# A change to a kernel

A Trainium2 kernel in Tile for eight cores. Each change is traced through the code before it is run; then its result is given, and at the end why.

## The inputs

From the reference program:

~~~python
D_MODEL = 1024
BATCH = 1
SEQ = 512
DEPTH = 2
CHUNK = 64
N_META = 16
SSM_GROUP = 16
SSM_GROUPS = D_MODEL // SSM_GROUP
SSM_STATE = 64
SSM_DT_MIN = 1e-3
SSM_DT_MAX = 1e-1
N_HEADS = 16
N_KV_HEADS = 4
HEAD_DIM = 64
Q_PER_KV = N_HEADS // N_KV_HEADS
WINDOW = 128
WINDOW_CHUNKS = WINDOW // CHUNK
QKV_DIM = (N_HEADS + 2 * N_KV_HEADS) * HEAD_DIM
D_FF = -(-8 * D_MODEL // (3 * 256)) * 256
RMS_EPS = 1e-5
NEG_INF = -1e30
kernel_name = "interleaved_s5_swa_sink_hybrid"
_drawn_inputs = setup_float32
def setup_float32(seed: int = 0) -> dict:
    key = jax.random.key(0)
    ks = jax.random.split(key, 24)
    n_ssm = (DEPTH + 1) // 2
    n_att = DEPTH // 2
    f32 = jnp.float32
    nrm = lambda k, shape, s: jax.random.normal(k, shape, f32) * s
    n_idx = jnp.arange(SSM_STATE, dtype=f32)
    return {
        "x": nrm(ks[0], (BATCH, SEQ, D_MODEL), 1.0),
        "meta_tokens": nrm(ks[1], (N_META, D_MODEL), 1.0),
        "ln_mix": 1.0 + nrm(ks[2], (DEPTH, D_MODEL), 0.02),
        "ln_ffn": 1.0 + nrm(ks[3], (DEPTH, D_MODEL), 0.02),
        "ssm_lam_re": -0.5 + nrm(ks[4], (n_ssm, SSM_GROUPS, SSM_STATE), 0.01),
        "ssm_lam_im": math.pi * n_idx[None, None, :] + nrm(ks[5], (n_ssm, SSM_GROUPS, SSM_STATE), 0.01),
        "ssm_log_dt": jax.random.uniform(ks[6], (n_ssm, SSM_GROUPS), f32,
                                         minval=math.log(SSM_DT_MIN), maxval=math.log(SSM_DT_MAX)),
        "ssm_b_re": nrm(ks[7], (n_ssm, SSM_GROUPS, SSM_STATE, SSM_GROUP), (2 * SSM_GROUP) ** -0.5),
        "ssm_b_im": nrm(ks[8], (n_ssm, SSM_GROUPS, SSM_STATE, SSM_GROUP), (2 * SSM_GROUP) ** -0.5),
        "ssm_c_re": nrm(ks[9], (n_ssm, SSM_GROUPS, SSM_GROUP, SSM_STATE), SSM_STATE ** -0.5),
        "ssm_c_im": nrm(ks[10], (n_ssm, SSM_GROUPS, SSM_GROUP, SSM_STATE), SSM_STATE ** -0.5),
        "ssm_d": nrm(ks[11], (n_ssm, D_MODEL), 1.0),
        "ssm_w_glu_a": nrm(ks[12], (n_ssm, D_MODEL, D_MODEL), D_MODEL ** -0.5),
        "ssm_w_glu_b": nrm(ks[13], (n_ssm, D_MODEL, D_MODEL), D_MODEL ** -0.5),
        "attn_w_qkv": nrm(ks[14], (n_att, D_MODEL, QKV_DIM), D_MODEL ** -0.5),
        "attn_b_qkv": nrm(ks[15], (n_att, QKV_DIM), 0.02),
        "attn_sinks": nrm(ks[16], (n_att, N_HEADS), 0.5),
        "attn_w_o": nrm(ks[17], (n_att, N_HEADS * HEAD_DIM, D_MODEL), (N_HEADS * HEAD_DIM) ** -0.5),
        "attn_b_o": nrm(ks[18], (n_att, D_MODEL), 0.02),
        "ffn_w_gate": nrm(ks[19], (DEPTH, D_MODEL, D_FF), D_MODEL ** -0.5),
        "ffn_w_up": nrm(ks[20], (DEPTH, D_MODEL, D_FF), D_MODEL ** -0.5),
        "ffn_w_down": nrm(ks[21], (DEPTH, D_FF, D_MODEL), D_FF ** -0.5),
        "ln_f": 1.0 + nrm(ks[22], (D_MODEL,), 0.02),
    }
def setup_float32(seed=0):
    import zlib
    import numpy as np
    out = dict(_drawn_inputs(seed))
    spreads = {}
    factors = {'ln_mix': 5.061,
     'ln_ffn': 2.93,
     'ssm_lam_re': 64.0,
     'attn_b_qkv': 2.863,
     'attn_sinks': 64.0,
     'attn_b_o': 19.821,
     'ln_f': 7.964}
    for name, (base, spread) in spreads.items():
        noise = np.random.default_rng([zlib.crc32(name.encode()), seed]).standard_normal(out[name].shape)
        drawn = base * np.exp(spread * noise) if base else spread * noise
        out[name] = __import__('jax').numpy.asarray(drawn.astype(out[name].dtype))
    for name, factor in factors.items():
        out[name] = (out[name] * factor).astype(out[name].dtype)
    return out
def setup_inputs():
    return {k: jnp.asarray(v).astype(jnp.bfloat16) for k, v in setup_float32(0).items()}
~~~

## The kernel

This version passes the check below. Parts that the changes do not touch are left out, as marked.

~~~python
import math
import concourse.bass as bass
from concourse import mybir
ALL = ("core_a", "core_b", "hbm")
G8 = [list(range(8))]
BF = mybir.dt.bfloat16
F32 = mybir.dt.float32
HF = mybir.dt.float16
AF = mybir.ActivationFunctionType
OP = mybir.AluOpType
AX = mybir.AxisListType
D = 1024
T = 8
NCH = 66
TOK = ((0, 144), (144, 128), (272, 128), (400, 128))
DF = 352
EPS = 1e-5
MAGIC = 12582912.0
NS = 3
class Bank:
    def __init__(self, shape, dt, name):
        self.shape, self.dt, self.name, self.t = shape, dt, name, None
    def __call__(self):
        return self.t
class Eng:
    last = None
    def __init__(self, e):
        self.e = e
    def __getattr__(self, name):
        f = getattr(self.e, name)
        def call(*a, **k):
            Eng.last = f(*a, **k)
            return Eng.last
        return call
class Op:
    pass
class Sched:
    LAT = 0.13
    ENGS = ("IN", "PE", "ACT", "DVE", "POOL", "SP")
    def __init__(self, psp):
        self.psp, self.ops, self.writer, self.readers, self.m = psp, [], {}, {}, 0
    def __call__(self, eng, cost, outs, ins, fn, dma=0.0):
        op = Op()
        op.eng, op.cost, op.fn, op.dma, op.m, op.seq = eng, cost, fn, dma, self.m, len(self.ops)
        op.deps, op.users, op.banks, op.outk = set(), [], [], [getattr(k, 'name', k) for k in outs]
        for k in ins:
            if k in self.writer:
                op.deps.add(self.writer[k])
            self.readers.setdefault(k, []).append(op)
        for k in outs:
            if k in self.writer:
# ... lines 52 to 56 left out
        for d in op.deps:
            d.users.append(op)
        for k in list(outs) + list(ins):
            b = k[0] if isinstance(k, tuple) else k
            if isinstance(b, Bank) and b not in op.banks:
                op.banks.append(b)
        self.ops.append(op)
    def plan(self, prio, spare, ahead):
        left, bank, of_m = {}, {}, {}
        avail = {e: [] for e in self.ENGS}
        for op in self.ops:
            op.n, op.ready = len(op.deps), 0.0
            of_m[op.m] = of_m.get(op.m, 0) + 1
            for b in op.banks:
                left[b] = left.get(b, 0) + 1
            if op.n == 0:
                avail[op.eng].append(op)
        free_at = {i: 0.0 for i in range(8)}
        eng_free = {e: 0.0 for e in self.ENGS}
        dma_free = end = 0.0
        work = {}
        order = []
        while len(order) < len(self.ops):
            lead = min(m for m, c in of_m.items() if c)
            best = None
# ... lines 82 to 134 left out
    def emit(self):
        if PLAN:
            return self.replay()
        for op in reversed(self.ops):
            op.tail = op.cost + op.dma + max((u.tail + self.LAT for u in op.users), default=0.0)
        best = None
        for w in (0.0, 4.0, 8.0, 12.0, 16.0, 24.0, 40.0, 100.0):
            for spare in (0, 2):
                for ahead in (0.0, 0.4, 0.8):
                    r = self.plan(lambda op: w * op.m - op.tail, spare, ahead)
                    if r and (best is None or r[0] < best[0]):
                        best = r + ((w, spare, ahead),)
        end, order, bank, how = best
        end, order, bank = self.plan(lambda op: how[0] * op.m - op.tail, how[1], how[2])
        Sched.last = order
        Sched.bankmap = bank
        done, loads, pool = [], [], None
        for op in order:
            for b in op.banks:
                if b.t is None:
                    b.t = self.psp.tile(b.shape, b.dt, name=b.name, tag=f"bank{bank[b]}")
            Eng.last = None
            op.ins = op.fn()
            if op.eng != "POOL":
                op.ins = Eng.last
            if op.eng == "POOL" and op.ins is not None:
                if pool is not None:
                    self.hold(op.ins, pool)
                pool = op.ins
            if op.eng == "SP":
                gate = [d for d in done if d.end <= op.start]
                if gate:
                    self.hold(op.ins, max(gate, key=lambda d: d.end).ins)
                if op.dma > 0.1:
                    if len(loads) >= 3:
                        self.hold(op.ins, loads[-3])
                    loads.append(op.ins)
            elif op.eng in ("PE", "ACT", "DVE") and op.ins is not None:
                done.append(op)
    def replay(self):
# ... lines 175 to 182 left out
        for op in Sched.last:
            for b in op.banks:
                if b.t is None:
                    b.t = self.psp.tile(b.shape, b.dt, name=b.name, tag=f"bank{banks[ids[b]]}")
# ... lines 187 to 201 left out
PLAN = None
# ... lines 203 to 225 left out
PARTS = ((0, 34), (34, 32))
def bc(ap, axis, n):
    ap = ap.unsqueeze(axis)
    shape = list(ap.shape)
    shape[axis] = n
    return ap.to_broadcast(shape)
def kernel(tc, ins, outs):
    nc = tc.nc
    from contextlib import ExitStack
    with ExitStack() as st:
        sb = st.enter_context(tc.sbuf_pool(name="sb", bufs=1))
        ps = st.enter_context(tc.psum_pool(name="ps", bufs=1))
        build(tc, nc, ins, outs[0], sb, ps)
def build(tc, nc, ins, out, sb, psp):
    pe, ve, ac, po, sy = (Eng(e) for e in (nc.tensor, nc.vector, nc.scalar, nc.gpsimd, nc.sync))
    def S(shape, dt, name):
        return sb.tile(shape, dt, name=name)
    def X(shape, dt, name, tag):
        return sb.tile(shape, dt, name=name, tag=tag)
    def tt(eng, o, a, b, op):
        return eng.tensor_tensor(out=o, in0=a, in1=b, op=op)
    def ts(eng, o, a, s1, s2, op0, op1=OP.bypass):
        return eng.tensor_scalar(out=o, in0=a, scalar1=s1, scalar2=s2, op0=op0, op1=op1)
    def stt(o, a, s, b, op0, op1):
        return ve.scalar_tensor_tensor(out=o, in0=a, scalar=s, in1=b, op0=op0, op1=op1)
    def act(o, i, f, **k):
        return ac.activation(out=o, in_=i, func=f, **k)
    def mm(o, l, r, start, stop):
        return pe.matmul(o, l, r, start=start, stop=stop)
# ... lines 255 to 261 left out
    AGP = "R p f -> S p R f"
# ... lines 263 to 317 left out
    JT = S([128, 128], BF, "JT")
# ... lines 319 to 333 left out
    def hold(dma, ins):
        tc.add_manual_dep(dma.ins, ins.ins.name, mybir.DependencyInfo(mybir.DependencyClass.Sync, mybir.DependencyReason.DATA),
                          reason="paces the loads between the exchanges")
    o = Sched(psp)
    o.hold = hold
    cnt = [0]
    def Bk(shape, dt, name):
        cnt[0] += 1
        return Bank(shape, dt, f"{name}_{cnt[0]}")
# ... lines 343 to 348 left out
    def mms(out, pairs, ncol, outs, ins):
        def go():
            ps_, o_ = pairs(), out()
            for i, (l, r) in enumerate(ps_):
                last = mm(o_, l, r, i == 0, i == len(ps_) - 1)
            return last
        o("PE", ncol, outs, ins, go)
    def table(name, cost=1.28):
        o("ACT", cost, ["tab"], [], lambda: ac.preload_act_table_set(name))
    for k_, t_ in (("lam", 3.0), ("ldt", 2.8), ("xs", 4.2), ("sp", 4.4), ("tab", 2.0), ("braw", 5.0), ("rows", 6.5), ("craw", 6.0)):
        o("IN", t_, [k_], [], lambda: None)
    after = []
    def load(key, dma, dst, src, cost=0.5):
        o("SP", cost, [key], list(after), lambda: sy.dma_start(out=dst, in_=src), dma=dma)
    def load_rows(key, dst, src, dma, step=4):
        for k0 in range(0, 8, step):
            load((key, k0), dma * step / 8, dst[:, k0:k0 + step, 0:src.shape[2]], src[:, k0:k0 + step])
# ... lines 366 to 369 left out
    def load_cols():
        for i, nm, l in ((0, "ln_ffn", 0), (1, "ln_mix", 1), (2, "ln_ffn", 1)):
            load(("cols", i), 0.06, cols[:, i:i + 1], col(ins[nm][l]))
        load(("cols", 3), 0.06, cols[:, 3:4], bqkv[bass.ds(pid * 128, 128)])
        for j in range(2):
            h = slice(64 * j, 64 * j + 64)
            load(("cols", 4, j), 0.06, cols[h, 4:5], bqkv[bass.ds(kvo + 1024 + 256 * j, 64)])
            load(("cols", 7, j), 0.06, cols[h, 7:8], ins["attn_sinks"][0:1, j:j + 1].to_broadcast([64, 1]))
        load(("cols", 6), 0.06, cols[:, 6:7], col(ins["attn_b_o"][0]))
    colkeys = [("cols", i) for i in (0, 1, 2, 3, 6)] + [("cols", i, j) for i in (4, 7) for j in range(2)]
    def load_gu(l):
        for i, nm in enumerate(("ffn_w_gate", "ffn_w_up")):
            load_rows(("wgu", l, i), wgu[l][:, i], kp(ins[nm][l]), 2.17)
    def load_dn(l):
        for i in range(2):
            load(("wdn", l, i), 0.8, wdn[l][:, i], ins["ffn_w_down"][l, 128 * i:128 * i + 128])
        load(("wdn", l, 2), 0.6, wdn[l][0:96, 2], ins["ffn_w_down"][l, 256:352])
    def loads0():
        after[:] = ["sp"]
        load_rows(("wglu", 1), wglu[:, 1], kp(ins["ssm_w_glu_b"][0]), 1.46)
        load_cols()
    def loads1():
        after[:] = ["ss0g"]
        load_rows(("wglu", 0), wglu[:, 0], kp(ins["ssm_w_glu_a"][0]), 1.46)
        load_gu(0)
        load_dn(0)
    def loads2():
        after[:] = [("GG", NC - 1)]
        load_rows("wq", wq[:], wqkv[:, :, bass.ds(pid * 128, 128)], 1.46)
        for j in range(2):
            load_rows(("wkv", j), wkv[:, :, j], wqkv[:, :, bass.ds(kvo + 1024 + 256 * j, 64)], 0.73)
        load_rows("wo", wo[:], kp(ins["attn_w_o"][0]), 1.46)
        load_gu(1)
        load_dn(1)
        load("lnf", 0.2, lnf[:], ins["ln_f"][:].partition_broadcast(32))
    NM = len(TOK)
    NT = [n for _, n in TOK]
    M0 = [16 if t == 0 else 0 for t, _ in TOK]
    NR = [n - z for n, z in zip(NT, M0)]
    CH = PARTS
    NC = len(CH)
    part_of = [max(i for i, (c, _) in enumerate(CH) if 8 * c <= t) for t, _ in TOK]
    TRIG = "silu_and_others"
    LNEXP = "natural_log_exp_and_others"
    GELU = "gelu_apprx_tanh_and_others"
# ... lines 415 to 426 left out
    def ltr():
        for i in range(2):
            pe.transpose(plam()[:, i], lam[:, i], wide[0:8, 0:8])
    o("PE", 0.15, [plam], ["lam"], ltr)
    o("ACT", 0.1, ["dtt"], ["ldt", "tab"], lambda: act(dtt[:], ldt[:], AF.Exp))
    o("DVE", 0.08, ["lre"], [plam], lambda: ts(ve, lre[:], plam()[:, 0], -1e-4, None, OP.min))
    o("DVE", 0.08, ["lim"], [plam], lambda: ve.tensor_copy(lim[:], plam()[:, 1]))
    o("DVE", 0.08, ["a1"], ["lre", "dtt"], lambda: tt(ve, a1[:], lre[:], dtt[:], OP.mult))
    o("DVE", 0.08, ["f1"], ["lim", "dtt"], lambda: stt(f1[:], lim[:], 1.0 / (2 * math.pi), dtt[:], OP.mult, OP.mult))
    o("DVE", 0.2, ["am"], ["a1"], lambda: tt(ve, am[:], bc(a1[:], 2, 17), bc(kt[:], 1, 8), OP.mult))
    o("ACT", 0.2, ["mag"], ["am", "tab"], lambda: act(mag[:], am[:], AF.Exp))
    o("DVE", 0.2, ["ph"], ["f1"], lambda: tt(ve, ph[:], bc(f1[:], 2, 17), bc(kt[:], 1, 8), OP.mult))
    o("DVE", 0.14, ["rr"], ["ph"], lambda: ts(ve, rr[:], ph[:], MAGIC, -MAGIC, OP.add, OP.add))
    o("DVE", 0.2, ["ph"], ["ph", "rr"], lambda: tt(ve, ph[:], ph[:], rr[:], OP.subtract))
    table(TRIG)
    o("ACT", 0.2, ["sn0"], ["ph", "tab"], lambda: act(sn0[:], ph[:], AF.Sin, scale=6.283185))
    o("DVE", 0.22, ["rr"], ["ph"], lambda: stt(rr[:], ph[:], -1.0, ph[:], OP.mult, OP.max))
    o("ACT", 0.2, ["cs0"], ["rr", "tab"], lambda: act(cs0[:], rr[:], AF.Sin, scale=-6.283185, bias=halfpi[:]))
    xT = Bk([128, 8, NCH], BF, "xT")
    xg = X([NCH, 8, T, 16], BF, "xg", "X10")
    xv = xs[:].rearrange("c t (g p) -> c g t p", g=8)
    for h in range(2):
        o("DVE", 0.21, [("xg", h)], ["xs"], lambda h=h: ve.tensor_copy(xg[:, 4 * h:4 * h + 4], xv[:, 4 * h:4 * h + 4]))
    def xtr(h):
        for g in range(4 * h, 4 * h + 4):
            pe.transpose(xT()[:, g], xg[:, g].rearrange("c t p -> c (t p)"), wide[0:NCH, 0:NCH])
    for h in range(2):
        o("PE", 0.25, [(xT, h)], [("xg", h)], lambda h=h: xtr(h))
    sq = S([128, 8, NCH], BF, "sq")
    o("ACT", cA(528), ["sq"], [(xT, 0), (xT, 1)], lambda: act(sq[:], xT()[:], AF.Square))
    pss = Bk([8, NCH], F32, "pss")
    mms(lambda: pss()[:], lambda: [(blk[:], sq[:, g]) for g in range(8)], 0.35, [pss], ["sq"])
    ss0 = S([8, NCH], F32, "ss0")
    o("ACT", 0.15, ["ss0"], [pss], lambda: ac.copy(ss0[:], pss()[:]))
    ss0g = S([64, NCH], F32, "ss0g")
    def ssx():
        with tc.collective(replica_groups=G8, shared_outs=[ss0g[:]], sems=1, stream="s0_0") as cc:
            inc = cc.remote_dma_broadcast_einops(ss0g[:], ss0[:], remote_sem=cc.sems[0], repeat="R p f -> S (R p) f")
            cc.wait_inc(cc.sems[0], inc, acquire=[ss0g[:]])
    o("POOL", 0.15, ["ss0g"], ["ss0"], ssx, dma=0.4)
    loads0()
    loads1()
    V8 = lambda name: S([128, 8], F32, name)
    den, t0, qre, qim = (V8(n_) for n_ in ("den", "t0", "qre", "qim"))
    def qs():
        tt(ve, den[:], lre[:], lre[:], OP.mult)
        tt(ve, t0[:], lim[:], lim[:], OP.mult)
        tt(ve, den[:], den[:], t0[:], OP.add)
        ve.reciprocal(den[:], den[:])
        tt(ve, qre[:], lre[:], den[:], OP.mult)
        tt(ve, qim[:], lim[:], den[:], OP.mult)
    o("DVE", 0.9, ["q"], ["lre", "lim"], qs)
    LL = S([128, 2, 8, 17], F32, "LL")
# ... lines 480 to 484 left out
    def ffun():
        qr, qi = (bc(bc(q_[:], 2, 8), 1, 2) for q_ in (qre, qim))
        tt(ve, dif[:], LL[:, :, :, 0:8], LL[:, :, :, 1:9], OP.subtract)
        tt(ve, P1[:], dif[:], qr, OP.mult)
        tt(ve, P2[:], dif[:], qi, OP.mult)
        tt(ve, Fre[:], P1[:, 0], P2[:, 1], OP.add)
        tt(ve, Fim[:], P1[:, 1], P2[:, 0], OP.subtract)
    o("DVE", 1.1, ["F"], ["q", "Lre", "Lim"], ffun)
    gain = rows[:, 0].rearrange("p (g c) -> p g c", g=8)
    BA = S([128, 8, 16], F32, "BA")
    BB = S([128, 8, 16], F32, "BB")
# ... lines 496 to 500 left out
    CA = S([128, 8, 16], F32, "CA")
    CB = S([128, 8, 16], F32, "CB")
    C16 = S([128, 8, 16], HF, "C16")
    def ctr():
        for i in range(2):
            pe.transpose(pc()[:, i], craw[:, 2 * i:2 * i + 2].rearrange("p a n -> p (a n)"), ident)
    o("PE", 0.15, [pc], ["craw"], ctr)
    o("DVE", 0.2, ["CA"], [pc], lambda: ts(ve, CA[:], pc()[:, 0].rearrange("p (g c) -> p g c", g=8), nsgn[:], None, OP.mult))
    o("DVE", 0.2, ["CB"], [pc], lambda: ts(ve, CB[:], pc()[:, 1].rearrange("p (g c) -> p g c", g=8), -1.0, None, OP.mult))
    o("ACT", 0.2, ["C16"], ["CA"], lambda: ac.copy(C16[:], CA[:]))
    dgk = S([128, 8, 16], F32, "dgk")
    def dgf():
        tt(po, dgk[:], rows[:, 0].rearrange("p (g c) -> p g c", g=8), rows[:, 1].rearrange("p (g c) -> p g c", g=8), OP.mult)
        return tt(po, dgk[:], dgk[:], bc(skm[:], 1, 8), OP.mult)
    o("POOL", 0.7, ["dgk"], ["rows"], dgf)
    W1 = X([128, 8, T, 16], HF, "W1", "X12")
    W2 = X([128, 8, T, 16], HF, "W2", "X13")
    Wst = X([128, 8, 128], HF, "Wst", "X32")
    Wsw = X([128, 8, 128], HF, "Wsw", "X33")
    pg = Bk([128, 8, 16], F32, "pgk")
    for hf in range(2):
        gs = slice(4 * hf, 4 * hf + 4)
        eng, en, cst = ((po, "POOL", cP), (ve, "DVE", cD))[hf]
        o(en, cst(512), [("W2", hf)], ["BB", "F"],
          lambda gs=gs, eng=eng: tt(eng, W2[:, gs], bc(BB[:, gs], 2, T), bc(Fim[:, gs], 3, 16), OP.mult))
        o("DVE", cD(512), [("W1", hf)], ["BA", "F"],
          lambda gs=gs: tt(ve, W1[:, gs], bc(BA[:, gs], 2, T), bc(Fre[:, gs], 3, 16), OP.mult))
        pw = Bk([128, 4, 128], F32, "pw")
        def wtr(pw=pw, hf=hf):
            for i in range(4):
                g = hf * 4 + i
                mm(pw()[:, i], W1[:, g].rearrange("n t p -> n (t p)"), ident, True, False)
                mm(pw()[:, i], W2[:, g].rearrange("n t p -> n (t p)"), ident, False, True)
        o("PE", 0.6, [pw], [("W1", hf), ("W2", hf)], wtr)
        o("ACT", cA(512), [("Wst", hf)], [pw], lambda pw=pw, gs=gs: ac.copy(Wst[:, gs], pw()[:]))
        o("DVE", cD(256), [("Wsw", hf, 0)], [pw], lambda pw=pw, gs=gs: ve.tensor_copy(Wsw[:, gs, 0:64], pw()[:, :, 64:128]))
        o("ACT", cA(256), [("Wsw", hf, 1)], [pw],
          lambda pw=pw, gs=gs: ac.mul(out=Wsw[:, gs, 64:128], in_=pw()[:, :, 0:64], mul=-1.0))
        def kfun(hf=hf):
            for i in range(4):
                g = hf * 4 + i
                mm(pg()[:, g], W1[:, g].rearrange("n t p -> n (t p)"), C16[:, g], True, False)
                mm(pg()[:, g], W2[:, g].rearrange("n t p -> n (t p)"), C16[:, g], False, True)
        o("PE", 0.2, [(pg, hf)], [("W1", hf), ("W2", hf), "C16"], kfun)
    K16 = S([128, 8, 16], HF, "K16")
    o("DVE", 0.2, ["K16"], [(pg, 0), (pg, 1), "dgk"], lambda: tt(ve, K16[:], pg()[:], dgk[:], OP.add))
    M = S([128, 8, T, 16], HF, "M")
    for hf in range(2):
        pm = Bk([128, 4, 8, 16], F32, "pm")
        def mfun(hf=hf, pm=pm):
            for i in range(4):
                t = hf * 4 + i
                mm(pm()[:, i], wide[:, 16 * (7 - t):16 * (7 - t) + 128], K16[:], True, True)
        o("PE", 0.3, [pm], ["K16"], mfun)
        tsl = slice(hf * 4, hf * 4 + 4)
        if hf:
            o("DVE", cD(512), [("M", hf)], [pm], lambda pm=pm, tsl=tsl: ve.tensor_copy(M[:, :, tsl], pm()[:].rearrange("p t g c -> p g t c")))
        else:
            o("ACT", cA(512), [("M", hf)], [pm], lambda pm=pm, tsl=tsl: ac.copy(M[:, :, tsl], pm()[:].rearrange("p t g c -> p g t c")))
    E1 = X([128, 8, T, 16], HF, "E1", "X30")
    E2 = X([128, 8, T, 16], HF, "E2", "X31")
    E = S([128, 8, T, 16], HF, "E")
    EJ = S([128, 8, T, 16], HF, "EJ")
    for hf in range(2):
        gs = slice(4 * hf, 4 * hf + 4)
        o("POOL", cP(512), [("E1", hf)], ["CA", "Lre", "F", ("W2", 0)],
          lambda gs=gs: tt(po, E1[:, gs], bc(CA[:, gs], 2, T), bc(Lre[:, gs, 9:17], 3, 16), OP.mult))
        o("DVE", cD(512), [("E2", hf)], ["CB", "Lim", "F"],
          lambda gs=gs: tt(ve, E2[:, gs], bc(CB[:, gs], 2, T), bc(Lim[:, gs, 9:17], 3, 16), OP.mult))
        o("DVE", cD2(512), [("E", hf)], [("E1", hf), ("E2", hf)], lambda gs=gs: tt(ve, E[:, gs], E1[:, gs], E2[:, gs], OP.add))
        pj = Bk([128, 512], F32, "pj")
        fl2 = lambda t_, gs=gs: t_[:, gs].rearrange("p g t c -> p (g t c)")
        mms(lambda pj=pj: pj()[:], lambda fl2=fl2: [(Jm[:], fl2(E))], cPE(512), [pj], [("E", hf)])
        o("ACT", cA(512), [("EJ", hf)], [pj], lambda pj=pj, fl2=fl2: ac.copy(fl2(EJ), pj()[:]))
    phr = X([128, 8, NCH], F32, "phr", "X11")
    rrr = X([128, 8, NCH], F32, "rrr", "X20")
    sn = X([128, 8, NCH], F32, "sn", "X22")
    cs = X([128, 8, NCH], F32, "cs", "X23")
    o("DVE", cD(528), ["phr"], ["f1"], lambda: tt(ve, phr[:], bc(f1[:], 2, NCH), bc(kr[:], 1, 8), OP.mult))
    o("DVE", cD2(528), ["rrr"], ["phr"], lambda: ts(ve, rrr[:], phr[:], MAGIC, -MAGIC, OP.add, OP.add))
    o("DVE", cD(528), ["phr"], ["phr", "rrr"], lambda: tt(ve, phr[:], phr[:], rrr[:], OP.subtract))
    o("ACT", cA(528), ["sn"], ["phr", "tab"], lambda: act(sn[:], phr[:], AF.Sin, scale=6.283185))
    o("ACT", cA(528), ["rrr"], ["phr", "tab"], lambda: act(rrr[:], phr[:], AF.Abs))
    o("ACT", cA(528), ["cs"], ["rrr", "tab"], lambda: act(cs[:], rrr[:], AF.Sin, scale=-6.283185, bias=halfpi[:]))
    WD = [n + 1 if m < NC - 1 else n for m, (_, n) in enumerate(CH)]
    rate = []
    for m in range(NC):
        r = S([128, 8, WD[m]], F32, f"rate{m}")
        po.memset(r[:, :, 0:1], 0.0)
        rate.append(r)
        o("POOL", 0.4, [("rate", m)], ["mag", ("W2", 0)],
          lambda r=r, m=m: po.tensor_copy(r[:, :, 1:WD[m]], mag[:, :, 16:17].to_broadcast([128, 8, WD[m] - 1])))
    table(LNEXP)
    prs0 = Bk([128, NCH], F32, "prs0")
    rs0 = S([128, NCH], F32, "rs0")
    u = S([128, 8, NCH], HF, "u")
    mms(lambda: prs0()[:], lambda: [(selt[:].rearrange("k t p -> k (t p)"), ss0g[:])], 0.25, [prs0], ["ss0g"])
    o("ACT", 0.15, ["rs0"], [prs0, "tab"], lambda: act(rs0[:], prs0()[:], AF.Ln, bias=epst[:]))
    o("ACT", 0.15, ["rs0"], ["rs0", "tab"], lambda: act(rs0[:], rs0[:], AF.Exp, scale=-0.5))
# ... lines 600 to 606 left out
    def ssm(m):
        o.m = m * NM // NC
        c0, n = CH[m]
        wd = WD[m]
        p1 = Bk([128, 8, wd - 1], F32, "p1")
        p2 = Bk([128, 8, wd - 1], F32, "p2")
        wk_ = [("Wst", 0), ("Wst", 1)]
        wk2_ = [("Wsw", i, j) for i in range(2) for j in range(2)]
        def pin(p, w):
            for g in range(8):
                mm(p()[:, g], w[:, g], u[:, g, c0:c0 + wd - 1], True, True)
        o("PE", 0.3, [p1], wk_ + [("u", m)], lambda: pin(p1, Wst))
        o("PE", 0.3, [p2], wk2_ + [("u", m)], lambda: pin(p2, Wsw))
        cst, snt = cs[:, :, c0:c0 + wd], sn[:, :, c0:c0 + wd]
        b = X([128, 8, wd], F32, f"b{m}", f"X2{m}" if m else "X40")
        b2 = X([128, 8, wd - 1], F32, f"b2{m}", f"X3{m}")
        s = S([128, 8, wd], F32, f"s{m}")
        w = 8 * (wd - 1)
        o("DVE", cD(w), [("b", m)], [p1, "cs"], lambda: tt(ve, b[:, :, 1:wd], p1()[:], cst[:, :, 1:wd], OP.mult))
        o("DVE", cD(w), [("b2", m)], [p2, "sn"], lambda: tt(ve, b2[:], p2()[:], snt[:, :, 1:wd], OP.mult))
        o("DVE", cD(w), [("b", m)], [("b", m), ("b2", m)], lambda: tt(ve, b[:, :, 1:wd], b[:, :, 1:wd], b2[:], OP.add))
        if m == 0:
            o("DVE", 0.08, [("b0", m)], [], lambda: ve.memset(b[:, :, 0:1], 0.0))
        else:
            pc_, sp = carry[0], carry[1]
            o("DVE", 0.08, [("b0", m)], [("s", m - 1)], lambda: ve.tensor_copy(b[:, :, 0:1], sp[:, :, pc_:pc_ + 1]))
        fl = lambda t_: t_[:].rearrange("p g c -> p (g c)")
        o("DVE", 0.1 + 0.0021 * 8 * wd, [("s", m)], [("b", m), ("b0", m), ("rate", m)],
          lambda: ve.tensor_tensor_scan(out=fl(s), data0=fl(rate[m]), data1=fl(b), initial=0.0, op0=OP.mult, op1=OP.add))
        if len(carry) < 2:
            carry.append(None)
        carry[0], carry[1] = n, s
        q1 = S([128, 8, n], HF, f"q1{m}")
# ... lines 640 to 643 left out
        for k in range(2):
            py = Bk([n, 4, T, 16], F32, "py")
            def yfun(l, r, at, py=py, k=k):
                for i in range(4):
                    g = k * 4 + i
                    last = mm(py()[:, i], l(g), r[:, g], at == 0 and i == 0, at == 2 and i == 3)
                return last
            o("PE", 0.3, [py], [("u", m), ("M", 0), ("M", 1)], lambda f=yfun: f(lambda g: u[:, g, c0:c0 + n], M, 0))
            o("PE", 0.3, [py], [("q1", m), ("E", k)], lambda f=yfun: f(lambda g: q1[:, g], E, 1))
            o("PE", 0.3, [py], [("q2", m), ("EJ", k)], lambda f=yfun: f(lambda g: q2[:, g], EJ, 2))
            o("ACT", cA(512), [("gl", m, k)], [py, "tab"],
              lambda py=py, k=k: act(gl[:, :, k * 4:k * 4 + 4].rearrange("p t g c -> p g t c"), py()[:], AF.Gelu_apprx_tanh))
        pt = Bk([128, T, n], HF, "pt")
        def gtr():
            for t in range(T):
                pe.transpose(pt()[:, t], gl[:, t], id16[0:n, 0:n])
        o("PE", 0.5, [pt], [("gl", m, 0), ("gl", m, 1)], gtr)
        gsend[m] = S([128, n, T], HF, f"gs{m}")
        o("DVE", cD(8 * n), [("gs", m)], [pt], lambda: ve.tensor_copy(gsend[m][:], pt()[:].rearrange("p t c -> p c t")))
    h0 = S([128, NCH, T], BF, "h0")
    def resid0():
        o.m = 0
        hT = Bk([128, T, NCH], BF, "hT")
        def htr():
            for t in range(T):
                pe.transpose(hT()[:, t], xs[:, t], wide[0:NCH, 0:NCH])
        o("PE", 0.5, [hT], ["xs"], htr)
        o("ACT", cA(528), ["h0"], [hT], lambda: ac.copy(h0[:], hT()[:].rearrange("p t c -> p c t")))
    nsend = [0] * NM
    def exchange(m, dst, src, pat, how, outs, ins, n):
        def go():
            nsend[m] += 1
            with tc.collective(replica_groups=G8, shared_outs=[dst()], sems=1, stream=f"s{m}_{nsend[m] % NS}") as cc:
                inc = cc.remote_dma_broadcast_einops(dst(), src(), remote_sem=cc.sems[0], **{how: pat})
                cc.wait_inc(cc.sems[0], inc, acquire=[dst()])
        o("POOL", 0.15, outs, ins, go, dma=cX(n))
    def TB(shape, dt, name, tag=None):
        t = X(shape, dt, name, tag) if tag else S(shape, dt, name)
        return t
    kT = S([128, 528], HF, "kT")
    vT = S([128, 528], HF, "vT")
    vm = S([16, 64], HF, "vm")
    sink = colf[:, 7:8]
    qb = []
    for m in range(NM):
        qb.append(S([128, NR[m] // 64, 128], HF, f"qb{m}"))
        po.memset(qb[m][:], 0.0)
    selp = S([128, 48], HF, "selp")
    po.memset(selp[:], 0.0)
    self32 = S([128, 16], F32, "self32")
    ve.tensor_reduce(out=self32[:], in_=ident.rearrange("k (r p) -> k p r", r=8), axis=AX.X, op=OP.add)
    ve.tensor_copy(selp[:, 16:32], self32[:])
    vpid = ve.partition_id()
    gt_ = [S([128, 3, NT[m]], F32, f"gt{m}") for m in range(NM)]
    th_ = [S([128, 3, NT[m]], F32, f"th{m}") for m in range(NM)]
    G = lambda m: (gt_[m], ("gt", m))
    TH = lambda m: (th_[m], ("th", m))
    h1, h2, h3, hg, sg, R_, a_ = ([None] * NM for _ in range(7))
    def sigmoid(e, ek, x, xk, n):
        o("ACT", cA(n), [ek], [xk, "tab"], lambda: act(e, x, AF.Exp, scale=-1.0))
        o("ACT", cA(n), [ek], [ek], lambda: act(e, e, AF.Ln, bias=1.0))
        o("ACT", cA(n), [ek], [ek], lambda: act(e, e, AF.Exp, scale=-1.0))
    gg_ = [None] * NC
    def send_g(m):
        n = 8 * CH[m][1]
        gg_[m] = gg = S([128, 8, n], HF, f"gg{m}")
        exchange(o.m, lambda: gg[:], lambda: gsend[m][:].rearrange("p c t -> p (c t)"), AGP, "repeat", [("GG", m)], [("gs", m)], n)
    def glu(m):
        o.m = m
# ... lines 713 to 718 left out
        for i, p in ((1, pb), (0, pa)):
            mms(lambda p=p: p()[:], lambda i=i: [(wglu[:, i, k], gg[:, k, g0:g0 + n]) for k in range(8)], 8 * cPE(n), [p], [kg] + keys8(("wglu", i)))
        th, tk = TH(m)
        gt, gk = G(m)
        th, gt = th[:, 0], gt[:, 0]
        o("DVE", cD(n), [tk], [pb], lambda: ts(ve, th[:], pb()[:], -40.0, None, OP.max))
        sigmoid(th[:], tk, th[:], tk, n)
        o("DVE", cD(n), [gk], [pa, tk], lambda: tt(ve, gt[:], pa()[:], th[:], OP.mult))
        h1[m] = X([128, n], F32, f"h1{m}", f"h13{m}")
        o("DVE", cD(n), [("h1", m)], [gk, "h0"],
          lambda: tt(ve, h1[m][:], gt[:], h0[:, t0_ // 8:(t0_ + n) // 8].rearrange("p c t -> p (c t)"), OP.add))
    def send_h(m, res, rk, lncol, key, n):
        o.m = m
        ck = "a" if key == "c" else key
        hs = X([128, n], HF, f"hs{key}{m}", f"hs{ck}{m}")
        s2 = X([128, n], BF, f"s2{key}{m}", f"s2{ck}{m}")
# ... lines 735 to 738 left out
        o("DVE", cD2(n), [("hs", key, m)], [rk, "colf"], lambda: ts(ve, hs[:], res[:], colf[:, lncol:lncol + 1], None, OP.mult))
        exchange(m, lambda: g[:], lambda: hs[:], AGP, "repeat", [(f"X{xt}", m)], [("hs", key, m)], n)
        o("ACT", cA(n), [("s2", key, m)], [rk], lambda: act(s2[:], res[:], AF.Square))
        pr = Bk([1, n], F32, "pr")
        mms(lambda: pr()[:], lambda: [(onec[:], s2[:])], cPE(n), [pr], [("s2", key, m)])
        o("ACT", cA(n), [("ss", key, m)], [pr], lambda: ac.copy(ss[:], pr()[:]))
        exchange(m, lambda: q[:], lambda: ss[:], "R p f -> S (R p) f", "repeat", [("sg", m)], [("ss", key, m)], 1)
        prs = Bk([128, n], F32, "prs")
        R = X([128, n], F32, f"R{key}{m}", f"R{ck}{m}")
# ... lines 748 to 751 left out
        o("ACT", cA(n), [kR], [kR], lambda: act(R[:], R[:], AF.Exp, scale=-0.5))
        return (f"X{xt}", m)
    def up(m, l, hk, n):
        o.m = m
        a = a_[m] = TB([128, 3, n], HF, f"act{l}{m}", f"act{m}")
        g = hg[m]
        R, kR = R_[m]
        pg_ = Bk([128, 3, n], F32, "pgate")
        pu_ = Bk([128, 3, n], F32, "pup")
        for i, p in ((0, pg_), (1, pu_)):
            for f in range(3):
                mms(lambda p=p, f=f: p()[:, f],
                    lambda i=i, f=f: [(wgu[l][:, i, k, f * 128:f * 128 + 128], g[:, k]) for k in range(8)],
                    8 * cPE(n), [(p, f)], [hk] + keys8(("wgu", l, i)))
        gt, gk = G(m)
        th, tk = TH(m)
        gv, tv = gt[:, :, 0:n], th[:, :, 0:n]
        gf, uf = [(pg_, f) for f in range(3)], [(pu_, f) for f in range(3)]
        o("DVE", cD(3 * n), [gk], gf + [kR], lambda: tt(ve, gv, pg_()[:], bc(R[:], 1, 3), OP.mult))
        o("DVE", cD2(3 * n), [gk], [gk], lambda: ts(ve, gv, gv, -40.0, None, OP.max))
        sigmoid(tv, tk, gv, gk, 3 * n)
        o("DVE", cD(3 * n), [gk], [gk, tk], lambda: tt(ve, gv, gv, tv, OP.mult))
        o("DVE", cD(3 * n), [("act", m)], [gk] + uf, lambda: tt(ve, a[:], gv, pu_()[:], OP.mult))
# ... lines 775 to 790 left out
                o("DVE", cD(nr_ * n), [("X2", m, i)], ks, lambda o_=o_, pd=pd: ve.tensor_copy(o_, pd()[:]))
# ... lines 792 to 797 left out
        R, kR = R_[m]
# ... lines 799 to 815 left out
        R, kR = R_[m]
# ... lines 817 to 846 left out
        def vt():
            for i, c in enumerate(cs_):
                if c == 0:
                    pe.transpose(pvw()[0:64, 0], vT[64:128, 16:80], idv)
                else:
                    pe.transpose(pvw()[:, i], vT[64:128, 16 + 64 * (c - 1):16 + 64 * (c + 1)], idv)
            if m == 0:
                pe.transpose(pvw()[0:16, 4], vT[64:128, 0:16], idv)
        near = sorted({chunk_m[max(c - 1, 0)] for c in cs_} | {m})
        o("PE", 0.4, [pvw], [("vT", i) for i in near], vt)
        def vcopy():
            if m == 0:
                ve.tensor_copy(vw[0:64, 0], pvw()[0:64, 0])
                ve.tensor_copy(vw[:, 1:nc_], pvw()[:, 1:nc_])
                ve.tensor_copy(vm[:], pvw()[0:16, 4])
            else:
                ve.tensor_copy(vw[:], pvw()[:, 0:nc_])
# ... lines 864 to 879 left out
            def scores(sc=sc, cc_=cc_, pr_=pr_):
                for i, c in enumerate(cc_):
                    lq = qb[m][:, 2 * pr_ + i]
                    if c < 2:
                        w_ = 80 if c == 0 else 144
                        mm(sc()[:, i, 0:w_], lq, kT[:, 0:w_], True, True)
                    else:
                        mm(sc()[:, i, 0:16], lq, kT[:, 0:16], True, True)
                        mm(sc()[:, i, 16:144], lq, kT[:, 16 + 64 * (c - 1):16 + 64 * (c + 1)], True, True)
            near = sorted({chunk_m[max(c - 1, 0)] for c in cc_} | {0})
            o("PE", 0.3, [sc], [("qb", m, 0), ("qb", m, 1)] + [("kT", i, j) for i in near for j in range(2)], scores)
            def rowmax(sc=sc, nk=nk, mx=mx, nm=nm):
                if nk[0] < 144:
                    ve.tensor_reduce(out=mx[:, 0:1], in_=sc()[:, 0, 0:80], axis=AX.X, op=OP.max)
                    ve.tensor_reduce(out=mx[:, 1:2], in_=sc()[:, 1], axis=AX.X, op=OP.max)
                else:
                    ve.tensor_reduce(out=mx[:], in_=sc()[:], axis=AX.X, op=OP.max)
                ts(ve, mx[:], mx[:], 0.125, sink, OP.mult, OP.max)
                ts(ve, nm[:], mx[:], -1.0, None, OP.mult)
            o("DVE", 0.8, [("nm", tg)], [sc], rowmax)
            def expo(sc=sc, nk=nk, nm=nm, p_=p_, l_=l_, es=es):
                for i in range(2):
                    act(p_[:, i, 0:nk[i]], sc()[:, i, 0:nk[i]], AF.Exp, scale=0.125, bias=nm[:, i:i + 1],
                        accum_out=l_[:, i:i + 1])
                act(es[:], nm[:], AF.Exp, bias=sink)
            o("ACT", 1.0, [("p", tg), ("l", tg)], [("nm", tg), sc], expo)
            def norm(p_=p_, l_=l_, es=es, nk=nk):
                tt(ve, l_[:], l_[:], es[:], OP.add)
                ve.reciprocal(l_[:], l_[:])
                for i in range(2):
                    ts(ve, p_[:, i, 0:nk[i]], p_[:, i, 0:nk[i]], l_[:, i:i + 1], None, OP.mult)
            o("DVE", 0.75, [("p", tg)], [("p", tg), ("l", tg)], norm)
            ptw = Bk([128, 4, 128], HF, "ptw")
            def ptrans(p_=p_, ptw=ptw, nk=nk):
                for i in range(2):
                    pe.transpose(ptw()[0:nk[i] - 16, i], p_[:, i, 16:nk[i]], id16[:])
                    pe.transpose(ptw()[0:16, 2 + i], p_[:, i, 0:16], id16[:])
            o("PE", 0.35, [ptw], [("p", tg)], ptrans)
            def pcopy(pT=pT, ptw=ptw, nk=nk):
                if nk[0] < 144:
                    ac.copy(pT[0:64, 0], ptw()[0:64, 0])
                    ac.copy(pT[:, 1], ptw()[:, 1])
                else:
                    ac.copy(pT[:], ptw()[:, 0:2])
            o("ACT", cA(256), [("pT", tg)], [ptw], pcopy)
            o("DVE", cD(256), [("pTm", tg)], [ptw], lambda pTm=pTm, ptw=ptw: ve.tensor_copy(pTm[:], ptw()[0:16, 2:4]))
            def pv(pT=pT, pTm=pTm, nk=nk, pr_=pr_):
                for i in range(2):
                    w_ = nk[i] - 16
                    o_ = po_()[:, 2 * pr_ + i]
                    mm(o_, vw[0:w_, 2 * pr_ + i], pT[0:w_, i], True, False)
                    mm(o_, vm[:], pTm[:, i], False, True)
            o("PE", 0.35, [(po_, pr_)], [("pT", tg), ("pTm", tg), ("vw", m), "vm"], pv)
        pvs = [(po_, i) for i in range(npair)]
        o("DVE", cD(nr), [("oT", m, 0)], pvs, lambda: ve.tensor_copy(oT[0:64], po_()[:, :, 0:64]))
# ... lines 935 to 943 left out
    def tail(m):
# ... lines 945 to 950 left out
        def rtr():
            for tl in range(nt):
                pe.transpose(pt()[:, tl], hb[:, tl * 128:tl * 128 + 128], id16[:])
        o("PE", 0.1 * nt, [pt], [("hb", m)], rtr)
        resT = S([128, nt, 128], HF, f"resT{m}")
        o("DVE", cD(nr), [("resT", m)], [pt], lambda: ve.tensor_copy(resT[:], pt()[:]))
        pr = Bk([128, nt], F32, "prk")
        q = sg[m]
        def rsum():
            for tl in range(nt):
                mm(pr()[:, tl:tl + 1], q[:, tl * 128:tl * 128 + 128], one8[:, 0:1], True, True)
# ... lines 962 to 968 left out
        for tl in range(nt):
            for ch in range(2):
# ... lines 971 to 979 left out
                else:
                    o("ACT", cA(512), [("X2", m, tl, ch)], [pd, ("rt", m)],
                      lambda o_=o_, pd=pd, rc=rc: act(o_, pd()[:], AF.Copy, scale=rc))
        def addres():
            mine = part[:, :, bass.ds(vpid, 1)].rearrange("p t a b -> p t (a b)")
            tt(ve, mine, mine, resT[:], OP.add)
        pk_ = [("X2", m, tl, ch) for tl in range(nt) for ch in range(2)]
        o("DVE", cD2(nr) + 0.1, pk_, pk_ + [("resT", m)], addres)
        rcv = TB([128, nt, 1024], HF, f"frcv{m}", f"X4{m}")
        exchange(m, lambda: rcv[:].rearrange("p a b -> p (a b)"), lambda: part[:].rearrange("p a r b -> p (a r b)"),
                 "R (S p) f -> S (R p) f", "rearrange", [("X4", m)], pk_, nr)
        np_ = 16 * nt
        fs = S([np_, 4], F32, f"fs{m}")
        ob = X([np_, 2, 512], BF, f"ob{m}", f"ob{m % 2}")
        pfs = []
        for ch in range(2):
            pf = Bk([np_, 512], F32, "pf")
            pfs.append(pf)
            junk = X([np_, 512], BF, f"junk{m}{ch}", f"junk{ch}")
            mms(lambda pf=pf: pf()[:], lambda ch=ch: [(selp[:, 16 - 16 * tl:16 - 16 * tl + np_], rcv[:, tl, ch * 512:ch * 512 + 512])
                                                     for tl in range(nt)], nt * cPE(512), [pf], [("X4", m)])
            o("ACT", cA(512), [("fs", m, ch)], [pf],
              lambda ch=ch, pf=pf, junk=junk: act(junk[:], pf()[:], AF.Square, accum_out=fs[:, ch:ch + 1]))
# ... lines 1003 to 1006 left out
        for ch in range(2):
            o("DVE", cD(512), [("ob", m, ch)], [pfs[ch], ("fs", m, 3), "lnf"],
              lambda ch=ch: stt(ob[:, ch], pfs[ch]()[:], fs[:, 3:4], lnf[0:np_, ch * 512:ch * 512 + 512], OP.mult, OP.mult))
        fo = TB([128, nt, 1024], BF, f"fo{m}", f"X0{m}")
        for tl in range(nt):
            exchange(m, lambda tl=tl: fo[:, tl], lambda tl=tl: ob[16 * tl:16 * tl + 16].rearrange("p a b -> p (a b)"),
                     "R p f -> S (R p) f", "repeat", [("X0", m, tl)], [("ob", m, 0), ("ob", m, 1), ("X0", m)], nr // nt)
        def store():
            for tl in range(nt):
                t0_ = TOK[m][0] + M0[m] - 16 + 128 * tl
                (sy, ac)[tl].dma_start(out=out[0, t0_:t0_ + 128], in_=fo[:, tl])
        o("POOL", 0.01, [("out", m)], [("X0", m, tl) for tl in range(nt)], store)
    def colcopy():
        ve.tensor_copy(colf[:, 0:5], cols[:, 0:5])
        ve.tensor_copy(colf[:, 6:8], cols[:, 6:8])
# ... lines 1022 to 1026 left out
    table(LNEXP)
    hk = [None] * NM
    for m in range(NM):
        glu(m)
        hk[m] = send_h(m, h1[m], ("h1", m), 0, "a", NT[m])
    loads2()
    for m in range(NM):
        up(m, 0, hk[m], NT[m])
        down0(m)
        hk[m] = send_h(m, h2[m], ("h2", m), 1, "b", NT[m])
    for m in range(NM):
        qkv(m, hk[m])
        attn(m)
        hk[m] = send_h(m, h3[m], ("h3", m), 2, "c", NR[m])
    for m in range(NM):
        up(m, 1, hk[m], NR[m])
        tail(m)
    ET = mybir.EngineType
    with tc.manual_schedule(engines={ET.PE, ET.Activation, ET.DVE, ET.SP}):
        o.emit()
~~~

## The check

Each version is built for the chip and then run in the instruction-level simulator with its race detector on. The run must end, and the outputs must be finite and agree with the reference within bounds. A version can fail by a data race, a semaphore race, a deadlock, NaN or inf, wrong values, a read of memory that it has not written, or a refusal by the build. The simulator fills memory that was never written with NaN and refuses most reads of bytes that still belong to an earlier tile. Tile gives a tile its slot at its first write; tiles of one tag take their slots in the order in which the code first writes them, while other ready work may be reordered; a deadlock over slots is found when the kernel is built. The race detector takes semaphore waits and drains, with what follows from them, as order. Queue order serves between TensorE's matmuls and transposes, except in the row-tile case below; on another engine it does not order a compute instruction's write after an earlier compute instruction's read, whatever the distance. It also counts as data races, when nothing orders them, two engines on one PSUM bank and 32-partition quadrant, reads included; two matmuls from different row tiles of one tiling mode into one bank and quadrant; and two Pool instructions in which different Q7 cores both read or both write the same 16 partitions, the cores being counted from each operand's start partition. A wait on an engine's compute instruction covers its earlier compute instructions. Most reads of SBUF or PSUM bytes last written under another tensor's name are refused, padding included.

## Change 1, to the kernel above

~~~diff
--- before.py
+++ after.py
@@ -16,7 +16,6 @@
 DF = 352
 EPS = 1e-5
 MAGIC = 12582912.0
-NS = 3
 class Bank:
     def __init__(self, shape, dt, name):
         self.shape, self.dt, self.name, self.t = shape, dt, name, None
@@ -443,7 +442,7 @@
     o("DVE", 0.22, ["rr"], ["ph"], lambda: stt(rr[:], ph[:], -1.0, ph[:], OP.mult, OP.max))
     o("ACT", 0.2, ["cs0"], ["rr", "tab"], lambda: act(cs0[:], rr[:], AF.Sin, scale=-6.283185, bias=halfpi[:]))
     xT = Bk([128, 8, NCH], BF, "xT")
-    xg = X([NCH, 8, T, 16], BF, "xg", "X10")
+    xg = X([NCH, 8, T, 16], BF, "xg", "gt0")
     xv = xs[:].rearrange("c t (g p) -> c g t p", g=8)
     for h in range(2):
         o("DVE", 0.21, [("xg", h)], ["xs"], lambda h=h: ve.tensor_copy(xg[:, 4 * h:4 * h + 4], xv[:, 4 * h:4 * h + 4]))
@@ -459,10 +458,16 @@
     ss0 = S([8, NCH], F32, "ss0")
     o("ACT", 0.15, ["ss0"], [pss], lambda: ac.copy(ss0[:], pss()[:]))
     ss0g = S([64, NCH], F32, "ss0g")
-    def ssx():
-        with tc.collective(replica_groups=G8, shared_outs=[ss0g[:]], sems=1, stream="s0_0") as cc:
-            inc = cc.remote_dma_broadcast_einops(ss0g[:], ss0[:], remote_sem=cc.sems[0], repeat="R p f -> S (R p) f")
-            cc.wait_inc(cc.sems[0], inc, acquire=[ss0g[:]])
+    shared, room = [], []
+    def send(dst, src, **how):
+        i = len(shared)
+        shared.append(dst)
+        def go():
+            cc = room[0]
+            inc = cc.remote_dma_broadcast_einops(dst, src, remote_sem=cc.sems[i], **how)
+            cc.wait_inc(cc.sems[i], inc, acquire=[dst])
+        return go
+    ssx = send(ss0g[:], ss0[:], repeat="R p f -> S (R p) f")
     o("POOL", 0.15, ["ss0g"], ["ss0"], ssx, dma=0.4)
     loads0()
     loads1()
@@ -513,10 +518,10 @@
         tt(po, dgk[:], rows[:, 0].rearrange("p (g c) -> p g c", g=8), rows[:, 1].rearrange("p (g c) -> p g c", g=8), OP.mult)
         return tt(po, dgk[:], dgk[:], bc(skm[:], 1, 8), OP.mult)
     o("POOL", 0.7, ["dgk"], ["rows"], dgf)
-    W1 = X([128, 8, T, 16], HF, "W1", "X12")
-    W2 = X([128, 8, T, 16], HF, "W2", "X13")
-    Wst = X([128, 8, 128], HF, "Wst", "X32")
-    Wsw = X([128, 8, 128], HF, "Wsw", "X33")
+    W1 = X([128, 8, T, 16], HF, "W1", "gt2")
+    W2 = X([128, 8, T, 16], HF, "W2", "gt3")
+    Wst = X([128, 8, 128], HF, "Wst", "th2")
+    Wsw = X([128, 8, 128], HF, "Wsw", "th3")
     pg = Bk([128, 8, 16], F32, "pgk")
     for hf in range(2):
         gs = slice(4 * hf, 4 * hf + 4)
@@ -557,8 +562,8 @@
             o("DVE", cD(512), [("M", hf)], [pm], lambda pm=pm, tsl=tsl: ve.tensor_copy(M[:, :, tsl], pm()[:].rearrange("p t g c -> p g t c")))
         else:
             o("ACT", cA(512), [("M", hf)], [pm], lambda pm=pm, tsl=tsl: ac.copy(M[:, :, tsl], pm()[:].rearrange("p t g c -> p g t c")))
-    E1 = X([128, 8, T, 16], HF, "E1", "X30")
-    E2 = X([128, 8, T, 16], HF, "E2", "X31")
+    E1 = X([128, 8, T, 16], HF, "E1", "th0")
+    E2 = X([128, 8, T, 16], HF, "E2", "th1")
     E = S([128, 8, T, 16], HF, "E")
     EJ = S([128, 8, T, 16], HF, "EJ")
     for hf in range(2):
@@ -572,7 +577,7 @@
         fl2 = lambda t_, gs=gs: t_[:, gs].rearrange("p g t c -> p (g t c)")
         mms(lambda pj=pj: pj()[:], lambda fl2=fl2: [(Jm[:], fl2(E))], cPE(512), [pj], [("E", hf)])
         o("ACT", cA(512), [("EJ", hf)], [pj], lambda pj=pj, fl2=fl2: ac.copy(fl2(EJ), pj()[:]))
-    phr = X([128, 8, NCH], F32, "phr", "X11")
+    phr = X([128, 8, NCH], F32, "phr", "gt1")
     rrr = X([128, 8, NCH], F32, "rrr", "X20")
     sn = X([128, 8, NCH], F32, "sn", "X22")
     cs = X([128, 8, NCH], F32, "cs", "X23")
@@ -618,8 +623,8 @@
         o("PE", 0.3, [p1], wk_ + [("u", m)], lambda: pin(p1, Wst))
         o("PE", 0.3, [p2], wk2_ + [("u", m)], lambda: pin(p2, Wsw))
         cst, snt = cs[:, :, c0:c0 + wd], sn[:, :, c0:c0 + wd]
-        b = X([128, 8, wd], F32, f"b{m}", f"X2{m}" if m else "X40")
-        b2 = X([128, 8, wd - 1], F32, f"b2{m}", f"X3{m}")
+        b = X([128, 8, wd], F32, f"b{m}", f"Yb{m}")
+        b2 = X([128, 8, wd - 1], F32, f"b2{m}", f"Yc{m}")
         s = S([128, 8, wd], F32, f"s{m}")
         w = 8 * (wd - 1)
         o("DVE", cD(w), [("b", m)], [p1, "cs"], lambda: tt(ve, b[:, :, 1:wd], p1()[:], cst[:, :, 1:wd], OP.mult))
@@ -669,13 +674,8 @@
                 pe.transpose(hT()[:, t], xs[:, t], wide[0:NCH, 0:NCH])
         o("PE", 0.5, [hT], ["xs"], htr)
         o("ACT", cA(528), ["h0"], [hT], lambda: ac.copy(h0[:], hT()[:].rearrange("p t c -> p c t")))
-    nsend = [0] * NM
     def exchange(m, dst, src, pat, how, outs, ins, n):
-        def go():
-            nsend[m] += 1
-            with tc.collective(replica_groups=G8, shared_outs=[dst()], sems=1, stream=f"s{m}_{nsend[m] % NS}") as cc:
-                inc = cc.remote_dma_broadcast_einops(dst(), src(), remote_sem=cc.sems[0], **{how: pat})
-                cc.wait_inc(cc.sems[0], inc, acquire=[dst()])
+        go = send(dst(), src(), **{how: pat})
         o("POOL", 0.15, outs, ins, go, dma=cX(n))
     def TB(shape, dt, name, tag=None):
         t = X(shape, dt, name, tag) if tag else S(shape, dt, name)
@@ -694,8 +694,8 @@
     ve.tensor_reduce(out=self32[:], in_=ident.rearrange("k (r p) -> k p r", r=8), axis=AX.X, op=OP.add)
     ve.tensor_copy(selp[:, 16:32], self32[:])
     vpid = ve.partition_id()
-    gt_ = [S([128, 3, NT[m]], F32, f"gt{m}") for m in range(NM)]
-    th_ = [S([128, 3, NT[m]], F32, f"th{m}") for m in range(NM)]
+    gt_ = [X([128, 3, NT[m]], F32, f"gt{m}", f"gt{m}") for m in range(NM)]
+    th_ = [X([128, 3, NT[m]], F32, f"th{m}", f"th{m}") for m in range(NM)]
     G = lambda m: (gt_[m], ("gt", m))
     TH = lambda m: (th_[m], ("th", m))
     h1, h2, h3, hg, sg, R_, a_ = ([None] * NM for _ in range(7))
@@ -1042,5 +1042,7 @@
         up(m, 1, hk[m], NR[m])
         tail(m)
     ET = mybir.EngineType
-    with tc.manual_schedule(engines={ET.PE, ET.Activation, ET.DVE, ET.SP}):
-        o.emit()
+    with tc.collective(replica_groups=G8, shared_outs=shared, sems=len(shared)) as cc:
+        room.append(cc)
+        with tc.manual_schedule(engines={ET.PE, ET.Activation, ET.DVE, ET.SP}):
+            o.emit()
~~~

### Trace

1. The hunks in order:
   - `NS` is removed.
   - `xg` moves from tag X10 to gt0.
   - `ssx` no longer opens its own collective. A new `send` appends `dst` to `shared` and uses `cc.sems[i]` of `room[0]`.
   - `W1`, `W2`, `Wst`, `Wsw` move from X12, X13, X32, X33 to gt2, gt3, th2, th3.
   - `E1`, `E2` move from X30, X31 to th0, th1.
   - `phr` moves from X11 to gt1.
   - `b`, `b2` move from X40/X21 and X30/X31 to Yb0/Yb1 and Yc0/Yc1.
   - `exchange` evaluates `dst()` and `src()` at once and drops `nsend` and the streams.
   - `gt_`, `th_` become tagged tiles, tags gt0..gt3 and th0..th3.
   - One `tc.collective(... shared_outs=shared, sems=len(shared))` encloses the manual schedule.

2. Is `NS` still used? Its printed use was the `stream=` string in `exchange`, now removed. `nsend` goes with it. No printed line names either afterwards.

3. Does the index in `send` bind properly? `i = len(shared)` is a local of each call: 0 for `ss0g`, then 1 for the next exchange built, and so on. `go` closes over its own `i`, `dst`, `src` and `how`. `room[0]` is read only when `op.fn()` runs in `o.emit()`, after `room.append(cc)`. The name resolves.

4. Does early evaluation meet an unset object? For `send_g`, `gg` is assigned before `exchange`, and `gsend[m]` is set in `ssm(m)`. The call order of these two is in left-out lines. For `tail`, `rcv`, `fo`, `ob` are created above their calls. In `send_h`, `hs` is above; `g`, `q`, `ss` sit in left-out lines 735 to 738, ahead of the calls. Sources are SBUF tiles, not `Bank` objects that stay `None` until emission. Nothing printed breaks.

5. How many semaphores? Visible sends are 1 for `ss0g`, 2 for `GG`, 3 calls of `send_h` x 4 x 2 = 24, and in `tail` 1 + nt for each m. NR = 128, 128, 128, 128, so nt = 1 if it is the count of 128-token blocks, giving 8. That is 35, plus those of `down0` and `attn`, which are left out. The Trainium skill's overview gives 256 hardware semaphores per core, of which some are reserved; one per exchange is below that. Each semaphore has one increment source set and one wait, so two exchanges cannot meet each other's wait.

6. Retagged setup tiles against `gt_`/`th_`. First writes:
   - gt0: `xg` is read by `xtr`. `gt_[0]` is written in glu(0), which needs `GG`, hence `u`, hence `xT`.
   - gt1: `phr` is last read by `sn` and the Abs into `rrr`. `b` of part 0 needs "sn" and "cs", and GG 0 follows it.
   - gt2, gt3: `W1`, `W2` are last read by `wtr` and `kfun`. `Wst`, `Wsw` and `M` follow from those, before any gelu.
   - th0, th1: `E1`, `E2` are read into `E`, which `py` needs for both k.
   - th2, th3: `Wst`, `Wsw` are read by `pin` for m = 0 and 1. glu(2) needs its gathered part; part_of gives 272 >= 8 x 34 = 272, so part 1. Both `pin` calls precede it.
   
   Every reuse follows a true data path, so no slot cycle arises here.

7. Space. `phr` takes 8 x 66 x 4 = 2112 bytes against 128 x 12 = 1536 for gt1. The others become 2048 against 1728 or 1536. Yb and Yc add 1120 + 1024 + 1088 + 992 bytes. The growth is about 7.5 KB at most, and the total cannot be formed from the printed lines.

8. Do cross-core writes stay ordered without a collective per exchange? Formerly each exchange declared its own `shared_outs=[dst()]`, so the readiness of that buffer was established just before its use. Now this is done once, at entry. For `fo` a peer sends after receiving this core's part in `rcv`, which this core sent after `up(m, 1)` had read its gathered input. That dataflow orders the peer's write after the read, so an immediate cross-core race does not follow here.

9. What does the entry need of the slots? `shared_outs=shared` names every destination at once, ahead of all operations in `emit`. Peers may write any of them from then on, so each must own its bytes at entry. The moves of `xg`, `phr`, `W1`, `W2`, `E1`, `E2`, `Wst`, `Wsw` and `b` off X1m, X3m and X40 fit this: a setup tile first written inside could not take a slot already held by a destination. X20, X22, X23 stay, and X2 is the key of send sources (`part`).

10. Do two destinations share a tag? `sb` has `bufs=1`, so one tag is one slot. In `tail`, `rcv` has tag X4m and `fo` has tag X0m. The keys follow the tags: `(f"X{xt}", m)` for `g`, `("X4", m)` for `rcv`. The `fo` exchange has among its ins `("X0", m)`, a key different from its own outs `("X0", m, tl)`. It orders `fo` behind an earlier user of X0m. A gathered `g` of NR = 128 columns is 8 x 128 x 2 = 2048 bytes and `fo` is 1024 x 2 = 2048, the same size. The tag in `send_h` is left out, so that the earlier user is a destination is an inference.

11. A count supports it. Printed destinations per m are `g` for a, b, c, then `rcv` and `fo`: five large ones, before any of `down0` and `attn`. The X families are 0 to 4, of which X2 carries send sources, leaving four. With tags following keys, at least one family holds two destinations.

12. Take m = 0 and X00. At entry the first destination takes the only slot. The second needs it too, and must wait for the first one's release, which depends on its readers, the `up` matmuls. Those are emitted inside the collective, after its entry. Entry waits on the release and the release waits on entry. In the old code `fo` was named only in its own late collective, after those reads.

13. The riskiest change is the single entry over tagged destinations with `bufs=1`. Setup tiles, semaphores and cross-core dataflow close. The slot cycle of step 12 is found when the kernel is built, before any run. Its uncertainty is the hidden tag lines of `send_h`, `down0` and `attn`, and when the builder gives shared outputs their slots. Forecast: deadlock at the build.

Verdict before the run: it deadlocks (chance of passing: 37 in 100).

### Result

The version deadlocked.

~~~text
concourse.bass_interp.DeadlockException: Deadlock detected!
Tile hgc0_359 (needed by I-458, InstRemoteDMABroadcastHostgenTriggerAnt from kernel.py::1045) is waiting for a slot of tag 'X10' of pool 'sb' (bufs=1); all of that tag's slots are held by hga0_273.
Tile hgc1_376 (needed by I-458, InstRemoteDMABroadcastHostgenTriggerAnt from kernel.py::1045) is waiting for a slot of tag 'X11' of pool 'sb' (bufs=1); all of that tag's slots are held by hga1_280.
Tile hgc2_393 (needed by I-458, InstRemoteDMABroadcastHostgenTriggerAnt from kernel.py::1045) is waiting for a slot of tag 'X12' of pool 'sb' (bufs=1); all of that tag's slots are held by hga2_287.
Tile hgc3_410 (needed by I-458, InstRemoteDMABroadcastHostgenTriggerAnt from kernel.py::1045) is waiting for a slot of tag 'X13' of pool 'sb' (bufs=1); all of that tag's slots are held by hga3_294.
Tile frcv0_418 (needed by I-458, InstRemoteDMABroadcastHostgenTriggerAnt from kernel.py::1045) is waiting for a slot of tag 'X40' of pool 'sb' (bufs=1); all of that tag's slots are held by rcv0_299.
Tile fo0_423 (needed by I-458, InstRemoteDMABroadcastHostgenTriggerAnt from kernel.py::1045) is waiting for a slot of tag 'X00' of pool 'sb' (bufs=1); all of that tag's slots are held by og0_354.
Tile frcv1_429 (needed by I-458, InstRemoteDMABroadcastHostgenTriggerAnt from kernel.py::1045) is waiting for a slot of tag 'X41' of pool 'sb' (bufs=1); all of that tag's slots are held by rcv1_311.
Tile fo1_434 (needed by I-458, InstRemoteDMABroadcastHostgenTriggerAnt from kernel.py::1045) is waiting for a slot of tag 'X01' of pool 'sb' (bufs=1); all of that tag's slots are held by og1_371.
Tile frcv2_440 (needed by I-458, InstRemoteDMABroadcastHostgenTriggerAnt from kernel.py::1045) is waiting for a slot of tag 'X42' of pool 'sb' (bufs=1); all of that tag's slots are held by rcv2_323.
[cut]
~~~

## Why change 1 failed

Another version passed the same check. Against the failing version:

~~~diff
--- before.py
+++ after.py
@@ -677,9 +677,14 @@
     def exchange(m, dst, src, pat, how, outs, ins, n):
         go = send(dst(), src(), **{how: pat})
         o("POOL", 0.15, outs, ins, go, dma=cX(n))
+    base = {}
     def TB(shape, dt, name, tag=None):
-        t = X(shape, dt, name, tag) if tag else S(shape, dt, name)
-        return t
+        if tag is None or tag[:2] not in ("X0", "X1", "X4"):
+            return X(shape, dt, name, tag) if tag else S(shape, dt, name)
+        if tag not in base:
+            base[tag] = S([128, 8 * NT[int(tag[2:])]], HF, tag)
+        v = base[tag][:, 0:shape[1] * shape[2]]
+        return (v.bitcast(dt) if dt != HF else v).rearrange("p (a b) -> p a b", a=shape[1])
     kT = S([128, 528], HF, "kT")
     vT = S([128, 528], HF, "vT")
     vm = S([16, 64], HF, "vm")
~~~

The new line `with tc.collective(replica_groups=G8, shared_outs=shared, sems=len(shared)) as cc:` names every exchange destination in one place, ahead of all the work that `o.emit()` issues. The message puts this need on I-458, from that line.

The pool is opened with `bufs=1`, so each tag has one slot. Several tags carry two destinations. The lines that create `rcv0` and `og0` are left out; that these are destinations is inferred from their holding a slot before the work of `o.emit()` has been issued:

- X10 holds `hga0` and `hgc0`.
- X40 holds `rcv0` and `frcv0`.
- X00 holds `og0` and `fo0`.

I-458 therefore needs both tiles of a tag at once. The first takes the slot, and the second waits for its release. The first is released only after its readers, which are emitted inside the collective, so they come after I-458. The cycle closes for every listed tag.

In the passing kernel the same tag sharing was safe. Each `exchange` opened its own collective with `shared_outs=[dst()]`, and the later tile was named only when its own send was emitted, after the earlier readers.

The repair makes `TB` return views of one untagged tile per X0, X1 and X4 tag through `base[tag] = S(...)`. Two destinations then share one tile and need no second slot, which removes the cycle. Tile still tracks this core's reads and writes of those bytes. The deciding rule, that I-458 needs all listed slots together, comes from the message; that one tag with `bufs=1` has one slot comes from the code and the message.

On a chip. The build stops while the instructions are being ordered, so no program exists and nothing reaches a chip.

The trace in hindsight. Step 12 decided it, on steps 9 to 11, and the cause is the real one.

Step 7 is false: "about 7.5 KB at most". Yb and Yc add 4224 bytes, and the gt and th tags add 320 + 576 + 512 + 512 + 320 + 512 + 512 + 512 = 3776, so the new tags grow by 8000.

Step 12 is false for X00 in "depends on its readers, the `up` matmuls". The holder there is `og0`, not a gathered `hg`; the `up` account fits X10, held by `hga0`.

Steps 10 and 11 rested on left-out tag lines and on an inference that tags follow keys. The message confirms that inference for X0, X1 and X4. It also settles step 13's doubt: shared outputs are needed when the collective is entered.

To carry over. When many small collectives are merged into one that lists all `shared_outs`, list the pool tag of every destination and check that none of them needs a slot which another destination releases only through work emitted inside that collective.
